# A change to a kernel

A Trainium2 kernel in Tile. Each change is traced through the code before it is run; then its result is given, and at the end why.

## The inputs

From the reference program:

~~~python
D_MODEL = 1024
BATCH = 1
SEQ = 1024
DEPTH = 2
CHUNK = 64
Q_BLOCK = 128
N_MIXERS = 2
ATTN_HEADS = 8
ATTN_HEAD_DIM = D_MODEL // (2 * ATTN_HEADS)
ATTN_V_DIM = 2 * ATTN_HEAD_DIM
ROPE_THETA = 10000.0
LAMBDA_STD = 0.1
D_RNN = D_MODEL
RG_BLOCK = 256
RG_HEADS = D_RNN // RG_BLOCK
CONV_WIDTH = 4
RG_C = 8.0
D_FF = 4 * D_MODEL
NORM_EPS = 1e-6
SUBLN_EPS = 1e-5
kernel_name = "hybrid_diffattn_rglru_streaming"
_first_inputs = setup_inputs
_narrow_inputs = setup_inputs
~~~

The reference program's inputs, by name, type and shape:

~~~text
x: float32 [1, 1024, 1024]
mix_norm_g: float32 [2, 1024]
mlp_norm_g: float32 [2, 1024]
attn_w_qkv: float32 [1, 1024, 3072]
attn_w_o: float32 [1, 1024, 1024]
attn_lq1: float32 [1, 64]
attn_lk1: float32 [1, 64]
attn_lq2: float32 [1, 64]
attn_lk2: float32 [1, 64]
attn_subln_g: float32 [1, 128]
rec_w_x: float32 [1, 1024, 1024]
rec_w_y: float32 [1, 1024, 1024]
rec_conv_w: float32 [1, 4, 1024]
rec_conv_b: float32 [1, 1024]
rec_w_a: float32 [1, 4, 256, 256]
rec_b_a: float32 [1, 1024]
rec_w_i: float32 [1, 4, 256, 256]
rec_b_i: float32 [1, 1024]
rec_lambda: float32 [1, 1024]
rec_w_o: float32 [1, 1024, 1024]
mlp_w1: float32 [2, 1024, 4096]
mlp_w2: float32 [2, 4096, 1024]
final_norm_g: float32 [1024]
~~~

## The kernel

This version passes the check below.

~~~python
import math
from contextlib import ExitStack
import numpy as np
import concourse.bass as bass
import concourse.tile as tile
from concourse import mybir
from concourse.masks import make_identity
F32 = mybir.dt.float32
F32R = mybir.dt.float32r
AF = mybir.ActivationFunctionType
ALU = mybir.AluOpType
AX = mybir.AxisListType
P = 128
D = 1024
S = 1024
NK = D // P
NT = S // P
H = 8
HD = 64
DFF = 4096
CH = 512
EPS = 1e-6
SUBLN_EPS = 1e-5
LAMBDA_INIT = 0.8 - 0.6 * math.exp(-0.3 * 0)
NEG = -3.0e38
def rope_tables():
    inv = np.float32(1.0) / np.power(10000.0, np.arange(0, HD, 2) / HD).astype(np.float32)
    ang = np.arange(S, dtype=np.float32)[:, None] * inv[None, :]
    cos = np.cos(ang.astype(np.float64)).astype(np.float32).T
    sin = np.sin(ang.astype(np.float64)).astype(np.float32).T
    c = np.concatenate([cos, cos, cos, cos], axis=0)
    s = np.concatenate([-sin, sin, -sin, sin], axis=0)
    return np.ascontiguousarray(c), np.ascontiguousarray(s)
class Trunk:
    def __init__(self, ctx, tc, ins, out):
        self.tc, self.nc, self.ins, self.out = tc, tc.nc, ins, out
        self.const = ctx.enter_context(tc.tile_pool(name="const", bufs=1))
        self.big = ctx.enter_context(tc.tile_pool(name="big", bufs=1))
        self.small = ctx.enter_context(tc.tile_pool(name="small", bufs=4))
        self.dram = ctx.enter_context(tc.tile_pool(name="dram", bufs=1, space=bass.MemoryType.DRAM))
        self.ps = ctx.enter_context(tc.tile_pool(name="ps", bufs=1, space=bass.MemoryType.PSUM))
        self.ps1 = ctx.enter_context(tc.tile_pool(name="ps1", bufs=2, space=bass.MemoryType.PSUM))
        self.n = 0
        self.turn = 0
        self.w_lo = None
    def t4(self, name, dt=F32, shape=(P, 1024), tag="T"):
        self.n += 1
        return self.big.tile(list(shape), dt, tag=tag, name=f"{name}_{self.n}", bufs=BUFS[tag])
    def raw(self, src, shape):
        t = self.t4("raw", F32, shape, "R")
        self.nc.sync.dma_start(out=t, in_=src)
        return t
    def sm(self, name, w, bufs=4):
        return self.small.tile([P, w], F32, tag=name, name=name, bufs=bufs)
    def acc2(self):
        self.n += 1
        return self.ps.tile([P, 1024], F32, tag="S", name=f"acc_{self.n}", bufs=2)
    def accg(self):
        self.n += 1
        return self.ps.tile([P, 512], F32, tag="G", name=f"acg_{self.n}", bufs=2)
    def acc1(self):
        self.n += 1
        return self.ps1.tile([P, 512], F32, tag="B", name=f"acb_{self.n}")
    def split(self, src, shape, name, tag="T", hi_eng=None, lo_eng=None):
        nc = self.nc
        hi = self.t4(name + "h", F32R, shape, tag)
        lo = self.t4(name + "l", F32R, shape, tag)
        if hi_eng is None:
            nc.scalar.activation(out=hi, in_=src, func=AF.Copy)
        else:
            hi_eng.tensor_copy(out=hi, in_=src)
        (lo_eng or nc.vector).tensor_tensor(out=lo, in0=src, in1=hi.bitcast(F32), op=ALU.subtract)
        return hi, lo
    def mm3(self, out, lh, ll, rh, rl, start, stop):
        mm = self.nc.tensor.matmul
        mm(out, lh, rh, start=start, stop=False)
        mm(out, lh, rl, start=False, stop=False)
        mm(out, ll, rh, start=False, stop=stop)
    def w_cols(self, w, c0):
        raw = self.raw(w[:, c0 : c0 + P].rearrange("(k p) m -> p k m", p=P), (P, NK, P))
        return self.split(raw, (P, NK, P), "w", "W", lo_eng=self.w_lo)
    def setup(self):
        nc, ins, c = self.nc, self.ins, self.const
        self.ident = c.tile([P, P], F32, name="ident")
        make_identity(nc, self.ident)
        self.ones = c.tile([P, 1], F32, name="ones")
        nc.vector.memset(self.ones, 1.0)
        self.mhalf = c.tile([P, NT], F32, name="mhalf")
        nc.vector.memset(self.mhalf, -0.5)
        warm = c.tile([P, 1], F32, name="warm")
        nc.scalar.activation(out=warm, in_=self.ones, func=AF.Square)
    def load_columns(self, names, part):
        nc, ins, c = self.nc, self.ins, self.const
        rows = self.t4("rows", F32, (P, P))
        at = 0
        for name in names:
            src = ins[name]
            src = src.rearrange("o a (k p) -> (o a k) p", p=P) if len(src.shape) == 3 else src.rearrange("a (k p) -> (a k) p", p=P)
            n = src.shape[0]
            nc.sync.dma_start(out=rows[at : at + n], in_=src)
            self.col[name] = (part, at)
            at += n
        ps = self.acc1()
        nc.tensor.transpose(ps[:, :at], rows[:at], self.ident[:at, :at])
        cols = c.tile([P, at], F32, name=f"cols{part}")
        nc.vector.tensor_copy(out=cols, in_=ps[:, :at])
        self.cols.append(cols)
    def vec(self, name, k, n=1):
        part, at = self.col[name]
        return self.cols[part][:, at + k : at + k + n]
    def lambda_full(self):
        nc, ins = self.nc, self.ins
        l4 = self.t4("l4", F32, (P, 4, HD))
        for i, n in enumerate(("attn_lq1", "attn_lk1", "attn_lq2", "attn_lk2")):
            nc.sync.dma_start(out=l4[:, i, :], in_=ins[n].to_broadcast([P, HD]))
        pr = self.t4("lpr", F32, (P, 2, HD))
        nc.vector.tensor_tensor(out=pr, in0=l4[:, 0::2, :], in1=l4[:, 1::2, :], op=ALU.mult)
        sm = self.sm("lsum", 2, 1)
        nc.vector.tensor_reduce(out=sm, in_=pr, axis=AX.X, op=ALU.add)
        base = self.sm("lbase", 2, 1)
        nc.vector.memset(base, math.e)
        ex = self.sm("lexp", 2, 1)
        nc.gpsimd.tensor_tensor(out=ex, in0=base, in1=sm, op=ALU.pow)
        self.neglam = self.const.tile([P, 1], F32, name="neglam")
        nc.vector.scalar_tensor_tensor(out=self.neglam, in0=ex[:, 1:2], scalar=LAMBDA_INIT, in1=ex[:, 0:1],
                                       op0=ALU.subtract, op1=ALU.subtract)
    def rsqrt_small(self, src, scale, eps, w):
        nc = self.nc
        ms = self.sm("ms", w)
        nc.vector.tensor_scalar(out=ms, in0=src, scalar1=scale, scalar2=eps, op0=ALU.mult, op1=ALU.add)
        r = self.sm("rstd", w)
        nc.gpsimd.tensor_tensor(out=r, in0=ms, in1=self.mhalf[:, :w], op=ALU.pow)
        return r
    def load_rows(self, t, tag):
        xt = self.t4("xt", tag=tag)
        self.nc.sync.dma_start(out=xt, in_=self.ins["x"][0][t * P : (t + 1) * P, :])
        return xt
    def turn_rows(self, t, xt):
        nc = self.nc
        ts = slice(t * P, (t + 1) * P)
        mid = self.t4("xm", F32, (P, 4, P))
        kept = self.t4("xk", F32, (P, NK, P))
        for half, ps in ((0, self.acc2()), (4, self.accg())):
            for k in range(4):
                nc.tensor.transpose(ps[:, k * P : (k + 1) * P], xt[:, (half + k) * P : (half + k + 1) * P], self.ident)
            for k in range(4):
                src, g = ps[:, k * P : (k + 1) * P], self.vec("mix_norm_g", half + k)
                hi, lo = self.xg[half + k][0][:, ts], self.xg[half + k][1][:, ts]
                if half == 0:
                    nc.vector.tensor_scalar(out=hi, in0=src, scalar1=g, scalar2=None, op0=ALU.mult)
                    nc.vector.scalar_tensor_tensor(out=lo, in0=src, scalar=g, in1=hi.bitcast(F32), op0=ALU.mult, op1=ALU.subtract)
                else:
                    m = mid[:, k, :]
                    nc.scalar.activation(out=m, in_=src, func=AF.Copy, scale=g)
                    nc.scalar.activation(out=hi, in_=m, func=AF.Copy)
                    nc.gpsimd.tensor_tensor(out=lo, in0=m, in1=hi.bitcast(F32), op=ALU.subtract)
            nc.vector.tensor_copy(out=kept[:, half : half + 4, :], in_=ps.rearrange("p (k c) -> p k c", c=P)[:, 0:4, :])
        nc.sync.dma_start(out=self.xT.rearrange("(k p) c -> p k c", p=P)[:, :, ts], in_=kept)
    def row_stats(self, t, xt):
        nc = self.nc
        sq = self.t4("xsq")
        nc.scalar.activation(out=sq, in_=xt, func=AF.Square, accum_out=self.ss[:, t : t + 1])
        ms = self.sm("ms", 1)
        nc.vector.tensor_scalar(out=ms, in0=self.ss[:, t : t + 1], scalar1=1.0 / D, scalar2=EPS, op0=ALU.mult, op1=ALU.add)
        nc.gpsimd.tensor_tensor(out=self.rs[:, t : t + 1], in0=ms, in1=self.mhalf[:, :1], op=ALU.pow)
    def scaled_split(self, src, col, hi, lo):
        nc = self.nc
        nc.scalar.activation(out=hi, in_=src, func=AF.Copy, scale=col)
        nc.vector.scalar_tensor_tensor(out=lo, in0=src, scalar=col, in1=hi.bitcast(F32), op0=ALU.mult, op1=ALU.subtract)
    def norm_begin(self):
        self.new_xg = [None] * NK
        self.ssacc = None
    def norm_block(self, k, x, gname, g0):
        nc = self.nc
        hi, lo = self.t4("xgh", F32R), self.t4("xgl", F32R)
        self.scaled_split(x, self.vec(gname, g0 + k), hi, lo)
        self.new_xg[k] = (hi, lo)
        if self.ssacc is None:
            self.ssacc = self.t4("ssacc")
            nc.scalar.activation(out=self.ssacc, in_=x, func=AF.Square)
        else:
            sq = self.t4("sq")
            nc.scalar.activation(out=sq, in_=x, func=AF.Square)
            nc.vector.tensor_tensor(out=self.ssacc, in0=self.ssacc, in1=sq, op=ALU.add)
    def parts_begin(self):
        self.sx, self.z = [None] * 4, [None] * NK
        self.xD = [self.dram.tile([P, S], F32, name=f"x{self.n}_{m}") for m in range(NK)]
        self.ssacc = None
    def parts_block(self, k, gname, g0):
        nc = self.nc
        x = self.x[k]
        nc.sync.dma_start(out=self.xD[k], in_=x)
        z = self.z[k] = self.t4("z")
        nc.scalar.activation(out=z, in_=x, func=AF.Copy, scale=self.vec(gname, g0 + k))
        if self.ssacc is None:
            self.ssacc = self.t4("ssacc")
            nc.scalar.activation(out=self.ssacc, in_=x, func=AF.Square)
        else:
            sq = self.t4("sq")
            nc.scalar.activation(out=sq, in_=x, func=AF.Square)
            nc.gpsimd.tensor_tensor(out=self.ssacc, in0=self.ssacc, in1=sq, op=ALU.add)
        i = k % 4
        b, d = self.z[i], self.z[i + 4]
        if b is None or d is None:
            return
        l, r = slice(0, CH), slice(CH, S)
        t12, t34 = self.t4("t12"), self.t4("t34")
        sub = lambda out, x, y: nc.vector.tensor_tensor(out=out, in0=x, in1=y, op=ALU.subtract)
        sub(t12[:, l], b[:, r], b[:, l])
        sub(t12[:, r], d[:, r], t12[:, l])
        sub(t34[:, l], d[:, r], b[:, r])
        sub(t34[:, r], t12[:, r], d[:, l])
        b11 = self.t4("b11", F32R, (P, 2, CH))
        nc.scalar.activation(out=b11[:, 0], in_=b[:, l], func=AF.Copy)
        nc.vector.tensor_tensor(out=b11[:, 1], in0=b[:, l], in1=b11[:, 0].bitcast(F32), op=ALU.subtract)
        h2, l2 = self.split(d, (P, S), "b2", lo_eng=nc.gpsimd)
        h12, l12 = self.split(t12, (P, S), "t12")
        h34, l34 = self.split(t34, (P, S), "t34")
        self.sx[i] = {"B11": (b11[:, 0], b11[:, 1]), "B21": (h2[:, l], l2[:, l]), "B22": (h2[:, r], l2[:, r]),
                      "T1": (h12[:, l], l12[:, l]), "T2": (h12[:, r], l12[:, r]),
                      "T3": (h34[:, l], l34[:, l]), "T4": (h34[:, r], l34[:, r])}
    def spread(self, r):
        nc = self.nc
        rb = self.t4("rstdb")
        for half in range(2):
            pb = self.acc1()
            for j in range(4):
                t = half * 4 + j
                nc.tensor.matmul(pb[:, j * P : (j + 1) * P], r[:, t : t + 1].to_broadcast([P, P]), self.ident,
                                 start=True, stop=True)
            nc.scalar.activation(out=rb[:, half * CH : (half + 1) * CH], in_=pb, func=AF.Copy)
        return rb
    def norm_later(self):
        nc = self.nc
        ssacc = self.ssacc
        got, cols = [], []
        def columns():
            ps = self.acc1()
            for j in range(NT):
                nc.tensor.matmul(ps[:, j : j + 1], ssacc[:, j * P : (j + 1) * P], self.ones, start=True, stop=True)
            cols.append(self.rsqrt_small(ps[:, :NT], 1.0 / D, EPS, NT))
        def get():
            if not got:
                if not cols:
                    columns()
                got.append(self.spread(cols[0]))
            return got[0]
        get.columns = columns
        return get
    def gemm_steps(self, w, xs, sel, evict, tag=None):
        wh, wl = w
        n = len(xs)
        mm = self.nc.tensor.matmul
        if tag is None:
            self.turn += 1
            tag = "SSG"[self.turn % 3]
        if tag == "S":
            groups = [(self.acc2(), slice(0, S))]
        else:
            groups = [(self.accg(), slice(half * CH, (half + 1) * CH)) for half in range(2)]
        for ps, span in groups:
            parts = [(slice(c - span.start, c - span.start + CH), slice(c, c + CH)) for c in range(span.start, span.stop, CH)]
            for k, (xh, xl) in enumerate(xs):
                a, b = wh[:, k, sel], wl[:, k, sel]
                for pc, cs in parts:
                    mm(ps[:, pc], a, xh[:, cs], start=(k == 0), stop=False)
                    mm(ps[:, pc], a, xl[:, cs], start=False, stop=False)
                for pc, cs in parts:
                    mm(ps[:, pc], b, xh[:, cs], start=False, stop=(k == n - 1))
                if k == n - 1:
                    evict(span, ps)
                yield len(parts)
    def gemm_block(self, w, xs, sel, evict):
        for _ in self.gemm_steps(w, xs, sel, evict):
            pass
    def proj_block(self, w, c0, evict):
        self.gemm_block(self.w_cols(w, c0), self.xg, slice(0, P), evict)
    def load_and_project_v(self):
        nc, w = self.nc, self.ins["attn_w_qkv"][0]
        self.xg = [(self.t4("xgh", F32R), self.t4("xgl", F32R)) for _ in range(NK)]
        self.oT = [[self.dram.tile([P, S], F32, name=f"o{p}T{h}") for p in "hl"] for h in range(H - 1)]
        self.xT = self.dram.tile([D, S], F32, name="xT")
        self.ss = self.const.tile([P, NT], F32, name="ss0")
        self.rs = self.const.tile([P, NT], F32, name="rs0")
        self.v = []
        for c in range(2):
            parts = []
            if c == 0:
                rows = [self.load_rows(0, "T")]
            raws = []
            for k2 in range(NK // 2):
                if c == 0 and k2 == 3:
                    rows.append(self.load_rows(1, "T"))
                raws.append(self.raw(w[k2 * 256 : (k2 + 1) * 256, 2 * D + c * CH : 2 * D + (c + 1) * CH]
                                     .rearrange("(k p) m -> p k m", p=P), (P, 2, CH)))
            if c == 0:
                parts.append(self.split(raws[0], (P, 2, CH), "wv", lo_eng=nc.gpsimd))
                self.turn_rows(0, rows[0])
            for k2 in range(len(parts), NK // 2):
                parts.append(self.split(raws[k2], (P, 2, CH), "wv", lo_eng=nc.gpsimd if c else nc.vector))
            if c == 0:
                self.turn_rows(1, rows[1])
            vt = [self.t4("v", F32, (P, 2, CH)) for _ in range(NT // 2)]
            for t in range(NT):
                ts = slice(t * P, (t + 1) * P)
                ps = self.acc1()
                if c == 0 and t + 2 < NT:
                    rows.append(self.load_rows(t + 2, "R"))
                for k in range(NK):
                    wh, wl = parts[k // 2]
                    xh, xl = self.xg[k]
                    self.mm3(ps, xh[:, ts], xl[:, ts], wh[:, k % 2, :], wl[:, k % 2, :], k == 0, k == NK - 1)
                if c == 0:
                    if t + 2 < NT:
                        self.turn_rows(t + 2, rows[t + 2])
                    self.row_stats(t, rows[t])
                nc.scalar.activation(out=vt[t // 2][:, t % 2, :], in_=ps, func=AF.Copy, scale=self.rs[:, t : t + 1])
            self.v.append(vt)
    def load_rope(self):
        nc = self.nc
        cos, sin = rope_tables()
        self.cos, self.sin = self.t4("cos"), self.t4("sin")
        nc.sync.dma_start(out=self.cos, in_=nc.inline_tensor(cos, name="rope_cos").ap())
        nc.sync.dma_start(out=self.sin, in_=nc.inline_tensor(sin, name="rope_sin").ap())
        rb = self.spread(self.rs)
        nc.vector.tensor_tensor(out=self.cos, in0=self.cos, in1=rb, op=ALU.mult)
        nc.gpsimd.tensor_tensor(out=self.sin, in0=self.sin, in1=rb, op=ALU.mult)
    def swap_halves(self, q):
        sw = self.t4("sw")
        for d in range(4):
            s = d ^ 1
            self.nc.sync.dma_start(out=sw[d * 32 : d * 32 + 32], in_=q[s * 32 : s * 32 + 32])
        return sw
    def rope(self, q, sw, then):
        nc = self.nc
        self.idle.tensor_tensor(out=q, in0=q, in1=self.cos, op=ALU.mult)
        nc.gpsimd.tensor_tensor(out=sw, in0=sw, in1=self.sin, op=ALU.mult)
        def add():
            nc.vector.tensor_tensor(out=q, in0=q, in1=sw, op=ALU.add)
            then()
        self.later(R1, add)
    def stack_q(self, q):
        nc = self.nc
        qs = [self.t4("qs", F32R), self.t4("qs", F32R)]
        for c, (a, b) in enumerate(ROWS):
            nc.vector.tensor_copy(out=qs[c][a], in_=q[a])
        for c, (a, b) in enumerate(ROWS):
            self.idle.tensor_tensor(out=qs[c][b], in0=q[a], in1=qs[c][a].bitcast(F32), op=ALU.subtract)
        return qs
    def stack_k(self, k):
        nc = self.nc
        k1 = self.t4("k1", F32R)
        nc.vector.tensor_copy(out=k1, in_=k)
        k2 = [self.t4("k2", F32R), self.t4("k2", F32R)]
        for c, (a, b) in enumerate(ROWS):
            nc.vector.tensor_copy(out=k2[c][b], in_=k1[a].bitcast(F32))
        for c, (a, b) in enumerate(ROWS):
            self.idle.tensor_tensor(out=k2[c][a], in0=k[a], in1=k1[a].bitcast(F32), op=ALU.subtract)
        return k1, k2
    def proj_steps(self, h, kind, w, tag):
        t = self.t4(kind)
        scale = HD ** -0.5 if kind == "q" else 1.0
        def evict(cs, ps):
            self.nc.scalar.activation(out=t[:, cs], in_=ps, func=AF.Copy, scale=scale)
        yield from self.gemm_steps(w, self.xg, slice(0, P), evict, tag)
        sw = self.swap_halves(t)
        def stack():
            if kind == "q":
                self.qk[h][0] = self.stack_q(t)
            else:
                self.qk[h][1:] = self.stack_k(t)
        self.later(R0, lambda: self.rope(t, sw, stack))
    def scores(self, h, i):
        nc = self.nc
        n = (i + 1) * P
        qs, k1, k2 = self.qk[h]
        sums = self.sm("sums", 2)
        nmax = self.sm("nmax", 2)
        p = [self.t4("p"), self.t4("p")]
        cols = slice(i * P, (i + 1) * P)
        def products(c, out):
            rows = slice(c * HD, (c + 1) * HD)
            for c0 in range(0, n, CH):
                c1 = min(n, c0 + CH)
                nc.tensor.matmul(out[:, c0:c1], qs[c][:, cols], k2[c][:, c0:c1], start=True, stop=False)
                nc.tensor.matmul(out[:, c0:c1], qs[c][rows, cols], k1[rows, c0:c1], start=False, stop=True)
        def exps(c, src):
            nc.scalar.activation(out=p[c][:, :n], in_=src, func=AF.Exp, bias=nmax[:, c : c + 1],
                                 accum_out=sums[:, c : c + 1])
        if n <= CH:
            ps = self.acc2().rearrange("p (c n) -> p c n", c=2)
            for c in range(2):
                products(c, ps[:, c, :])
            nc.vector.memset(ps[0:64, :, n - 64 : n], NEG)
            nc.vector.tensor_reduce(out=nmax, in_=ps[:, :, :n], axis=AX.X, op=ALU.max, negate=True)
            second = lambda: exps(1, ps[:, 1, :n])
            exps(0, ps[:, 0, :n])
        else:
            pss = []
            for c in range(2):
                ps = self.acc2()
                products(c, ps)
                nc.vector.memset(ps[0:64, n - 64 : n], NEG)
                nc.vector.tensor_reduce(out=nmax[:, c : c + 1], in_=ps[:, :n], axis=AX.X, op=ALU.max, negate=True)
                pss.append(ps)
            second = lambda: exps(1, pss[1][:, :n])
            exps(0, pss[0][:, :n])
        return p, sums, second
    def combine(self, i, p, sums):
        nc = self.nc
        n = (i + 1) * P
        r = self.sm("rsum", 2, 8)
        nc.vector.reciprocal(out=r, in_=sums)
        f = self.sm("fac", 1)
        nc.vector.scalar_tensor_tensor(out=f, in0=sums[:, 0:1], scalar=r[:, 1:2], in1=self.neglam, op0=ALU.mult, op1=ALU.mult)
        nc.vector.scalar_tensor_tensor(out=p[0][:, :n], in0=p[1][:, :n], scalar=f, in1=p[0][:, :n], op0=ALU.mult, op1=ALU.add)
        return p[0], r
    def keys_first(self, i, a):
        nc = self.nc
        aT = self.t4("aT")
        outs = []
        for j0 in range(0, i + 1, 4):
            j1 = min(i + 1, j0 + 4)
            ps = self.acc1()
            for j in range(j0, j1):
                nc.tensor.transpose(ps[:, (j - j0) * P : (j - j0 + 1) * P], a[:, j * P : (j + 1) * P], self.ident)
            outs.append((aT[:, j0 * P : j1 * P], ps[:, : (j1 - j0) * P]))
        return aT, outs
    def weighted(self, h, i, aT, r, o4, ss):
        nc = self.nc
        ps = self.acc1()
        v = self.v[h // 4]
        e = slice((h % 4) * P, (h % 4 + 1) * P)
        for j in range(i + 1):
            nc.tensor.matmul(ps[:, :P], aT[:, j * P : (j + 1) * P], v[j // 2][:, j % 2, e], start=(j == 0), stop=(j == i))
        nc.scalar.activation(out=o4[:, i % 4, :], in_=ps[:, :P], func=AF.Copy, scale=r[:, 0:1])
        sq = self.sm("osq", P, 2)
        nc.scalar.activation(out=sq, in_=o4[:, i % 4, :], func=AF.Square, accum_out=ss[:, i % 4 : i % 4 + 1])
    def subln(self, o4, ss):
        r = self.rsqrt_small(ss, 1.0 / P, SUBLN_EPS, 4)
        self.nc.gpsimd.tensor_tensor(out=o4, in0=o4, in1=r[:, :, None].to_broadcast([P, 4, P]), op=ALU.mult)
    def turn_out(self, h, g, o4, o):
        nc = self.nc
        ps = self.acc1()
        for j in range(4):
            nc.tensor.transpose(ps[:, j * P : (j + 1) * P], o4[:, j, :], self.ident)
        cs = slice(g * CH, (g + 1) * CH)
        if o is not None:
            self.scaled_split(ps, self.g08, o[0][:, cs], o[1][:, cs])
        else:
            t, both = self.t4("ot", F32, (P, CH)), self.t4("ohl", F32R, (P, 2, CH))
            nc.scalar.activation(out=t, in_=ps, func=AF.Copy, scale=self.g08)
            def parts():
                nc.vector.tensor_copy(out=both[:, 0, :], in_=t)
                nc.gpsimd.tensor_tensor(out=both[:, 1, :], in0=t, in1=both[:, 0, :].bitcast(F32), op=ALU.subtract)
                for p in range(2):
                    nc.sync.dma_start(out=self.oT[h][p][:, cs], in_=both[:, p, :].bitcast(F32))
            self.later(R3, parts)
    def later(self, us, fn):
        if self.slot is None:
            fn()
            return
        s = self.slot
        while us > 0:
            us -= 2.8 + 0.65 * ORDER[s % NT]
            s += 1
        self.tasks.setdefault(s, []).append(fn)
    def attention(self):
        nc, w = self.nc, self.ins["attn_w_qkv"][0]
        self.qk = [[None, None, None] for _ in range(H)]
        self.w_lo = nc.gpsimd
        o = [None] * H
        wo = self.ins["attn_w_o"][0]
        blocks = [(h, kind) for h in range(H) for kind in "qk"]
        def w_proj(b):
            h, kind = blocks[b]
            return self.w_cols(w, (D if kind == "k" else 0) + h * P)
        def halves(h):
            parts = []
            for p in range(2):
                t = self.t4("o", F32R)
                nc.sync.dma_start(out=t.bitcast(F32), in_=self.oT[h][p])
                parts.append(t)
            return parts
        def ahead(steps, at, box, load):
            for n, step in enumerate(steps):
                if n == at:
                    box.append(load())
                yield step
        def fills():
            box = [w_proj(2)]
            first = []
            for b in range(2, len(blocks)):
                load = (lambda: w_proj(b + 1)) if b + 1 < len(blocks) else (lambda: self.w_out(wo, 0, 4, 0))
                if b in OLOAD:
                    first += [halves(h) for h in OLOAD[b]]
                yield from ahead(self.proj_steps(*blocks[b], box.pop(0), "G"), 5, box, load)
            self.x = []
            for m in range(NK):
                at = 3 if m % 2 == 1 and m < NK - 1 else -1
                wt = box[0] if m % 2 == 0 else box.pop(0)
                was = self.raw(self.xT[m * P : (m + 1) * P, :], (P, S))
                self.x.append(self.t4("x"))
                yield from ahead(self.out_block(first, wt, m, m % 2, False, None, "G"), at, box, lambda: self.w_out(wo, 0, 4, (m + 1) * P))
                y = self.x[m]
                self.later(1, lambda y=y, was=was: nc.gpsimd.tensor_tensor(out=y, in0=y, in1=was, op=ALU.add))
        self.slot = None
        self.idle = nc.vector
        for b in range(2):
            for _ in self.proj_steps(*blocks[b], w_proj(b), "S"):
                pass
        self.idle = nc.gpsimd
        fill = fills()
        done = 0
        def fill_to(n):
            nonlocal done
            while done < n:
                step = next(fill, None)
                if step is None:
                    break
                done += step
        rate = (FILL_TOTAL - FILL_LEAD - FILL_KEEP) / H
        fill_to(FILL_LEAD)
        self.tasks = {}
        work = {}
        LT, LW, LO = LAGS
        os = []
        s = -1
        with self.tc.manual_schedule(engines={EPE, EACT, EDVE, EPOOL}):
            while s + 1 < H * NT or work or self.tasks:
                s += 1
                self.slot = s
                h, pos = divmod(s, NT)
                i = ORDER[pos]
                def run(part):
                    f = (sum(map(sum, FILL_PART[:pos])) + sum(FILL_PART[pos][:part])) / sum(map(sum, FILL_PART))
                    if h < H:
                        fill_to(FILL_LEAD + rate * (h + f))
                    else:
                        fill_to(FILL_TOTAL - FILL_KEEP + FILL_KEEP * (3 * pos + part) / (3 * LO))
                os += [halves(g) for g in LATE.get(s - (H - 1) * NT, ())]
                exp2 = None
                if h < H:
                    if pos == 0:
                        if h == H - 1:
                            o[h] = [self.t4("oh", F32R), self.t4("ol", F32R)]
                        o4 = [self.t4("o4", F32, (P, 4, P)) for _ in range(2)]
                        ss = [self.sm("oss", 4) for _ in range(2)]
                    p, sums, exp2 = self.scores(h, i)
                    work[s] = [h, i, p, sums, o4[i // 4], ss[i // 4]]
                for fn in self.tasks.pop(s, ()):
                    fn()
                assert s not in self.tasks
                if exp2:
                    exp2()
                run(1)
                if s - LW in work:
                    wk = work.pop(s - LW)
                    self.weighted(*wk)
                    if wk[1] % 4 == 3:
                        self.later(1, lambda wk=wk: self.subln(wk[4], wk[5]))
                        self.later(R2, lambda wk=wk: self.turn_out(wk[0], wk[1] // 4, wk[4], o[wk[0]]))
                run(2)
                if s - LT in work:
                    wk = work[s - LT]
                    wk[2], outs = self.keys_first(wk[1], wk[2])
                    for dst, src in outs:
                        nc.scalar.activation(out=dst, in_=src, func=AF.Copy)
                run(3)
                if s in work:
                    wk = work[s]
                    wk[2], wk[3] = self.combine(wk[1], wk[2], wk[3])
            self.slot = None
            for _ in fill:
                pass
        self.os = os + [halves(h) for h in range(4 + len(os), H - 1)] + [o[H - 1]]
        self.w_lo = None
    def w_out(self, w, r0, nb, c0):
        width = 1024 // nb
        raw = self.raw(w[r0 : r0 + nb * P, c0 : c0 + width].rearrange("(k p) m -> p k m", p=P), (P, nb, width))
        return self.split(raw, (P, nb, width), "wo", "W", lo_eng=self.w_lo)
    def out_block(self, blocks, wt, m, j, add=True, done=None, tag=None):
        nc = self.nc
        def evict(cs, ps):
            if add:
                nc.vector.tensor_tensor(out=self.x[m][:, cs], in0=self.x[m][:, cs], in1=ps, op=ALU.add)
            else:
                nc.scalar.activation(out=self.x[m][:, cs], in_=ps, func=AF.Copy)
        yield from self.gemm_steps(wt, blocks, slice(j * P, (j + 1) * P), evict, tag)
        if done is not None:
            done(m)
    def out_group(self, blocks, w, r0, done=None, order=tuple(range(NK)), first=None, beside=()):
        nb = len(blocks)
        per = NK // nb
        wt = {} if first is None else {order[0] // per: first}
        beside = iter(beside)
        for m in order:
            g = m // per
            if g not in wt:
                wt[g] = self.w_out(w, r0, nb, g * per * P)
            for _ in self.out_block(blocks, wt[g], m, m % per, done=done):
                pass
            next(beside, lambda: None)()
    def pair_weights(self, w1, i):
        nc = self.nc
        top, low = (self.raw(w1[:, c : c + P].rearrange("(k p) m -> p k m", p=P), (P, NK, P)) for c in (i * P, DFF // 2 + i * P))
        a, b = slice(0, 4), slice(4, 8)
        s12, s34 = self.t4("s12", F32, (P, NK, P)), self.t4("s34", F32, (P, NK, P))
        sub = lambda out, x, y, op=ALU.subtract: nc.vector.tensor_tensor(out=out, in0=x, in1=y, op=op)
        th, tl = self.split(top, (P, NK, P), "wt", "W" if i else "T", lo_eng=nc.gpsimd)
        sub(s12[:, a], low[:, a], low[:, b], ALU.add)
        sub(s12[:, b], s12[:, a], top[:, a])
        sub(s34[:, a], top[:, a], low[:, a])
        sub(s34[:, b], top[:, b], s12[:, b])
        lw = self.t4("wl", F32R, (P, 2, 4, P))
        nc.scalar.activation(out=lw[:, 0], in_=low[:, b], func=AF.Copy)
        nc.vector.tensor_tensor(out=lw[:, 1], in0=low[:, b], in1=lw[:, 0].bitcast(F32), op=ALU.subtract)
        h12, l12 = self.split(s12, (P, NK, P), "ws")
        h34, l34 = self.split(s34, (P, NK, P), "ws")
        return {"A11": (th[:, a], tl[:, a]), "A12": (th[:, b], tl[:, b]), "A22": (lw[:, 0], lw[:, 1]),
                "S1": (h12[:, a], l12[:, a]), "S2": (h12[:, b], l12[:, b]),
                "S3": (h34[:, a], l34[:, a]), "S4": (h34[:, b], l34[:, b])}
    def hidden_pair(self, w, i, rb, before):
        nc = self.nc
        mm = nc.tensor.matmul
        steps = (("A11", "B11"), ("A12", "B21"), ("S2", "T2"), ("S3", "T3"), ("S1", "T1"), ("S4", "B22"), ("A22", "T4"))
        p1, p2, p4 = self.acc1(), self.accg(), self.accg()
        p67, p53 = self.acc2(), self.acc2()
        l, r = slice(0, CH), slice(CH, S)
        banks = (p1, p2, p67[:, l], p67[:, r], p53[:, l], p53[:, r], p4)
        def product(n, k, first, last):
            a, b = steps[n]
            (ah, al), (bh, bl) = w[a], self.sx[k][b]
            mm(banks[n], ah[:, k], bh, start=first, stop=False)
            mm(banks[n], ah[:, k], bl, start=False, stop=False)
            mm(banks[n], al[:, k], bh, start=False, stop=last)
        def add(out, x, y, op=ALU.add):
            nc.vector.tensor_tensor(out=out, in0=x, in1=y, op=op)
        t = self.t4("mt")
        top, low = self.t4("ct"), self.t4("cl")
        u2, u3 = t[:, l], t[:, r]
        def done(n):
            if n == 0:
                nc.scalar.activation(out=u2, in_=p1, func=AF.Copy)
            elif n == 1:
                add(top[:, l], u2, p2)
            elif n == 2:
                add(u2, u2, banks[2])
            elif n == 3:
                add(u3, u2, banks[3])
            elif n == 4:
                add(top[:, r], u2, banks[4])
                add(low[:, r], u3, banks[4])
            elif n == 5:
                add(top[:, r], top[:, r], banks[5])
            else:
                add(low[:, l], u3, p4, ALU.subtract)
        for n in range(7):
            for k in range(4):
                product(n, k, k == 0, k == 3)
            done(n)
            if n in before:
                before[n]()
        def finish():
            for c in (top, low):
                nc.gpsimd.tensor_tensor(out=c, in0=c, in1=rb(), op=ALU.mult)
            for c, b in ((top, i), (low, i + 16)):
                nc.scalar.activation(out=c, in_=c, func=AF.Relu)
                nc.scalar.activation(out=c, in_=c, func=AF.Square)
                nc.sync.dma_start(out=self.hid[b], in_=c)
        return finish
    def hidden_load(self, hs, b):
        hs.append(self.split(self.raw(self.hid[b], (P, S)), (P, S), "h", lo_eng=self.nc.gpsimd if b % 2 else self.nc.vector))
    def mlp_first(self, layer):
        self.w = self.pair_weights(self.ins["mlp_w1"][layer], 0)
    def mlp(self, layer, done, last):
        nc = self.nc
        w1, w2 = self.ins["mlp_w1"][layer], self.ins["mlp_w2"][layer]
        rb = self.norm_later()
        self.hid = [self.dram.tile([P, S], F32, name=f"hid{layer}_{b}") for b in range(DFF // P)]
        hs = []
        for i in range(16):
            now = self.w
            if i + 1 < 16:
                self.w = self.pair_weights(w1, i + 1)
            else:
                for b in range(GROUPS[0][0], sum(GROUPS[0])):
                    self.hidden_load(hs, b)
                first = self.w_out(w2, GROUPS[0][0] * P, GROUPS[0][1], 0)
            before = {RB_AT[0]: rb.columns, RB_AT[1]: finish} if i == 1 else {}
            finish = self.hidden_pair(now, i, rb, before)
            if i:
                finish()
        self.x = []
        def load_x(n):
            for m in range(len(self.x), min(n, NK)):
                self.x.append(self.t4("x"))
                nc.sync.dma_start(out=self.x[m], in_=self.xD[m])
        load_x(2)
        for g, (b0, nb) in enumerate(GROUPS):
            now, hs = hs, []
            if g + 1 < len(GROUPS):
                nxt = [lambda b=b, hs=hs: self.hidden_load(hs, b) for b in range(GROUPS[g + 1][0], sum(GROUPS[g + 1]))]
                if g == 0:
                    nxt = [lambda m=m, f=f: (load_x(m + 3), f()) for m, f in enumerate(nxt)]
                self.out_group(now, w2, b0 * P, first=first, beside=nxt)
            elif last:
                self.final_group(now, w2, b0 * P)
            else:
                self.out_group(now, w2, b0 * P, done)
            first = None
    def final_group(self, hs, w, r0):
        nc = self.nc
        gb = self.raw(self.ins["final_norm_g"][None, :].to_broadcast([P, D]), (P, D))
        ws = []
        for f in range(4):
            raw = self.raw(w[r0 + f * P : r0 + (f + 1) * P, :], (P, D))
            ws.append(self.split(raw, (P, D), "w2"))
        def turned(t):
            a = self.t4("xn")
            for k0 in (0, 4):
                ps = self.accg()
                for k in range(4):
                    nc.tensor.transpose(ps[:, k * P : (k + 1) * P], self.x[k0 + k][:, t * P : (t + 1) * P], self.ident)
                nc.scalar.activation(out=a[:, k0 * P : (k0 + 4) * P], in_=ps, func=AF.Copy)
            return a
        xn = []
        for t in range(NT):
            ts = slice(t * P, (t + 1) * P)
            if t + 1 < NT:
                ps = self.acc2()
                parts = [(slice(c, c + CH), ps[:, c : c + CH]) for c in (0, CH)]
            else:
                parts = [(slice(a, b), bank()[:, : b - a]) for a, b, bank in zip(TAIL, TAIL[1:], (self.acc1, self.acc1, self.accg, self.accg))]
            for cs, ps in parts:
                for f in range(4):
                    self.mm3(ps, hs[f][0][:, ts], hs[f][1][:, ts], ws[f][0][:, cs], ws[f][1][:, cs], f == 0, f == 3)
            if t == 0:
                xn.append(turned(0))
            if t + 1 < NT:
                xn.append(turned(t + 1))
            y, sq = self.t4("fy"), self.t4("fsq")
            ss = self.sm("fss", len(parts))
            for c, (cs, ps) in enumerate(parts):
                nc.vector.tensor_tensor(out=xn[t][:, cs], in0=xn[t][:, cs], in1=ps, op=ALU.add)
                nc.scalar.activation(out=sq[:, cs], in_=xn[t][:, cs], func=AF.Square, accum_out=ss[:, c : c + 1])
                nc.vector.tensor_tensor(out=y[:, cs], in0=xn[t][:, cs], in1=gb[:, cs], op=ALU.mult)
            st = self.sm("fst", 1)
            nc.vector.tensor_reduce(out=st, in_=ss, axis=AX.X, op=ALU.add)
            r = self.rsqrt_small(st, 1.0 / D, EPS, 1)
            for c in range(2):
                cs = slice(c * CH, (c + 1) * CH)
                if c:
                    nc.scalar.activation(out=y[:, cs], in_=y[:, cs], func=AF.Copy, scale=r)
                else:
                    nc.vector.tensor_scalar(out=y[:, cs], in0=y[:, cs], scalar1=r, scalar2=None, op0=ALU.mult)
                (nc.sync if c == 0 else nc.scalar).dma_start(out=self.out[0, ts, cs], in_=y[:, cs])
    def rec_constants(self):
        nc = self.nc
        lam = self.vec("rec_lambda", 0, 8)
        neg = self.sm("rc_n", 8, 1)
        nc.vector.tensor_scalar(out=neg, in0=lam, scalar1=-1.0, scalar2=None, op0=ALU.mult)
        na = self.sm("rc_a", 8, 1)
        nc.vector.tensor_tensor(out=na, in0=lam, in1=neg, op=ALU.min)
        base = self.sm("rc_b", 8, 1)
        nc.vector.memset(base, math.e)
        e = self.sm("rc_e", 8, 1)
        nc.gpsimd.tensor_tensor(out=e, in0=base, in1=na, op=ALU.pow)
        d = self.sm("rc_d", 8, 1)
        nc.vector.tensor_scalar(out=d, in0=e, scalar1=2.0, scalar2=None, op0=ALU.add)
        nc.vector.reciprocal(out=d, in_=d)
        z = self.sm("rc_z", 8, 1)
        nc.vector.tensor_tensor(out=z, in0=e, in1=d, op=ALU.mult)
        z2 = self.sm("rc_z2", 8, 1)
        nc.vector.tensor_tensor(out=z2, in0=z, in1=z, op=ALU.mult)
        s = self.sm("rc_s", 8, 1)
        nc.vector.tensor_scalar(out=s, in0=z2, scalar1=1.0 / 21, scalar2=None, op0=ALU.mult)
        for m in range(19, 1, -2):
            nc.vector.scalar_tensor_tensor(out=s, in0=s, scalar=1.0 / m, in1=z2, op0=ALU.add, op1=ALU.mult)
        nc.vector.scalar_tensor_tensor(out=s, in0=s, scalar=1.0, in1=z, op0=ALU.add, op1=ALU.mult)
        mx = self.sm("rc_m", 8, 1)
        nc.vector.tensor_scalar(out=mx, in0=neg, scalar1=0.0, scalar2=4.0, op0=ALU.max, op1=ALU.mult)
        self.sp4 = self.const.tile([P, 8], F32, name="sp4")
        nc.vector.scalar_tensor_tensor(out=self.sp4, in0=s, scalar=8.0, in1=mx, op0=ALU.mult, op1=ALU.add)
        self.nsp8 = self.const.tile([P, 8], F32, name="nsp8")
        nc.vector.tensor_scalar(out=self.nsp8, in0=self.sp4, scalar1=-2.0, scalar2=None, op0=ALU.mult)
    def conv(self, wx, c, rb):
        nc = self.nc
        xp = self.t4("xp")
        def evict(cs, ps):
            nc.vector.tensor_tensor(out=xp[:, cs], in0=ps, in1=rb()[:, cs], op=ALU.mult)
        self.proj_block(wx, c * P, evict)
        xb = self.t4("xb")
        cw = lambda i: self.vec("rec_conv_w", i * 8 + c)
        nc.scalar.activation(out=xb, in_=xp, func=AF.Identity, scale=cw(3), bias=self.vec("rec_conv_b", c))
        for i in range(3):
            d = 3 - i
            nc.vector.scalar_tensor_tensor(out=xb[:, d:], in0=xp[:, : S - d], scalar=cw(i), in1=xb[:, d:],
                                           op0=ALU.mult, op1=ALU.add)
        return xb, self.split(xb, (P, S), "xb", lo_eng=nc.vector if c % 2 else nc.gpsimd)
    def gelu2(self, wy, c, rb):
        nc = self.nc
        y = self.t4("y")
        def evict(cs, ps):
            nc.vector.tensor_tensor(out=y[:, cs], in0=ps, in1=rb()[:, cs], op=ALU.mult)
        self.proj_block(wy, c * P, evict)
        t = self.t4("gt")
        nc.scalar.activation(out=t, in_=y, func=AF.Square)
        nc.gpsimd.tensor_scalar(out=t, in0=t, scalar1=0.044715, scalar2=1.0, op0=ALU.mult, op1=ALU.add)
        nc.gpsimd.tensor_tensor(out=t, in0=t, in1=y, op=ALU.mult)
        nc.scalar.activation(out=t, in_=t, func=AF.Tanh, scale=math.sqrt(2.0 / math.pi))
        nc.vector.scalar_tensor_tensor(out=y, in0=t, scalar=1.0, in1=y, op0=ALU.add, op1=ALU.mult)
        return y
    def gate(self, w, g, xs, sel, name, b):
        nc = self.nc
        t = self.t4(name)
        def evict(cs, ps):
            nc.scalar.activation(out=t[:, cs], in_=ps, func=AF.Sigmoid, bias=b)
        self.gemm_block((w[0][:, g], w[1][:, g]), xs, sel, evict)
        return t
    def lru(self, r, ig, c, xb):
        nc = self.nc
        T = self.t4("T")
        nc.scalar.activation(out=T, in_=r, func=AF.Tanh, scale=self.sp4[:, c : c + 1])
        nc.scalar.activation(out=r, in_=r, func=AF.Exp, scale=self.nsp8[:, c : c + 1])
        nc.gpsimd.tensor_scalar(out=r, in0=r, scalar1=0.5, scalar2=0.5, op0=ALU.mult, op1=ALU.add)
        w = self.t4("w")
        nc.vector.scalar_tensor_tensor(out=w, in0=T, scalar=1.0, in1=r, op0=ALU.add, op1=ALU.mult)
        nc.vector.scalar_tensor_tensor(out=w, in0=w, scalar=2.0, in1=r, op0=ALU.subtract, op1=ALU.mult)
        nc.scalar.activation(out=r, in_=T, func=AF.Sqrt, scale=4.0)
        nc.vector.scalar_tensor_tensor(out=T, in0=T, scalar=1.0, in1=w, op0=ALU.subtract, op1=ALU.mult)
        nc.gpsimd.tensor_tensor(out=ig, in0=ig, in1=xb, op=ALU.mult)
        nc.vector.scalar_tensor_tensor(out=r, in0=r, scalar=-1.0, in1=w, op0=ALU.mult, op1=ALU.mult)
        nc.vector.tensor_tensor(out=r, in0=r, in1=ig, op=ALU.mult)
        nc.vector.tensor_tensor_scan(out=w, data0=T, data1=r, initial=0.0, op0=ALU.mult, op1=ALU.add)
        return w
    def recurrent(self, done):
        nc, ins = self.nc, self.ins
        wx, wy, wo = ins["rec_w_x"][0], ins["rec_w_y"][0], ins["rec_w_o"][0]
        self.xg = self.new_xg
        self.w_lo = nc.gpsimd
        rb = self.norm_later()
        ys = []
        for n in range(4):
            rg = self.t4("raw", F32, (P, 2, 2, 256), "R")
            for gi, g in enumerate(("rec_w_a", "rec_w_i")):
                nc.sync.dma_start(out=rg[:, gi], in_=ins[g][0, n].rearrange("(k p) m -> p k m", p=P))
            wg = self.split(rg, (P, 2, 2, 256), "wg")
            xbs, xss, gates, parts, hs = [], [], [], [], []
            def lrus(at, n, only=None):
                for j in range(2) if only is None else (only,):
                    if LRU_AT[n][j] == at:
                        hs.append(self.lru(*parts[j]))
            for j in range(2):
                xb, xs = self.conv(wx, 2 * n + j, rb)
                xbs.append(xb)
                xss.append(xs)
            gates.append(self.gelu2(wy, 2 * n, rb))
            for j in range(2):
                c = 2 * n + j
                sel = slice(j * P, (j + 1) * P)
                r = self.gate(wg, 0, xss, sel, "r", self.vec("rec_b_a", c))
                ig = self.gate(wg, 1, xss, sel, "ig", self.vec("rec_b_i", c))
                parts.append((r, ig, c, xbs[j]))
                lrus("A", n, j)
            lrus("B", n)
            gates.append(self.gelu2(wy, 2 * n + 1, rb))
            lrus("C", n)
            for k, many in OUT_AT[n]:
                self.out_group(sum(ys[k : k + many], []), wo, k * 256)
            lrus("D", n)
            ys.append([])
            for j in range(2):
                nc.vector.scalar_tensor_tensor(out=hs[j], in0=gates[j], scalar=0.5, in1=hs[j], op0=ALU.mult, op1=ALU.mult)
                ys[n].append(self.split(hs[j], (P, S), "ys", lo_eng=nc.gpsimd))
        k, many = OUT_AT[4]
        self.out_group(sum(ys[k : k + many], []), wo, k * 256, done, beside=[lambda: self.mlp_first(1)])
        self.w_lo = None
    def run(self, ctx):
        nc, tc = self.nc, self.tc
        self.setup()
        self.col, self.cols = {}, []
        self.load_columns(("mix_norm_g",), 0)
        self.load_and_project_v()
        self.load_columns(("mlp_norm_g", "rec_conv_w", "rec_conv_b", "rec_b_a", "rec_b_i", "rec_lambda", "attn_subln_g"), 1)
        self.g08 = self.const.tile([P, 1], F32, name="g08")
        self.nc.vector.tensor_scalar(out=self.g08, in0=self.vec("attn_subln_g", 0), scalar1=1.0 - LAMBDA_INIT,
                                     scalar2=None, op0=ALU.mult)
        self.lambda_full()
        self.load_rope()
        self.rec_constants()
        self.attention()
        wo = self.ins["attn_w_o"][0]
        self.parts_begin()
        self.mlp_first(0)
        self.out_group(self.os, wo, 512, lambda m: self.parts_block(m, "mlp_norm_g", 0), ORDER_A)
        def to_rec(m):
            if m == 0:
                self.norm_begin()
            self.norm_block(m, self.x[m], "mix_norm_g", 8)
        self.mlp(0, to_rec, False)
        def to_mlp(m):
            if m == 0:
                self.parts_begin()
            self.parts_block(m, "mlp_norm_g", 8)
        self.recurrent(to_mlp)
        self.mlp(1, None, True)
R0, R1, R2 = (3, 8, 13)
R3 = 3
LAGS = (1, 2, 4)
FILL_PART = [(1.24, 1.17, 0.33), (0.74, 1.39, 0.4), (0.52, 1.0, 0.14), (0.74, 1.26, 0.4), (0.74, 1.0, 0.56), (0.79, 0.94, 0.37), (0.89, 1.18, 0.4), (1.04, 1.23, 0.4)]
ORDER = (4, 5, 6, 7, 0, 1, 2, 3)
ROWS = ((slice(0, HD), slice(HD, P)), (slice(HD, P), slice(0, HD)))
EPE, EACT, EDVE, EPOOL = (getattr(mybir.EngineType, e) for e in ("PE", "Activation", "DVE", "Pool"))
FILL_TOTAL, FILL_LEAD, FILL_KEEP = (288, 30, 10)
OLOAD = {13: (0,), 14: (1, 2), 15: (3,)}
LRU_AT = ('BB', 'DD', 'AB', 'BB')
ORDER_A = (0, 1, 4, 5, 2, 3, 6, 7)
OUT_AT = ((), ((0, 1),), (), ((1, 1),), (2, 2))
LATE = {7: (4,)}
TAIL = (0, CH, 768, S)
RB_AT = (0, 2)
GROUPS = ((0, 4), (4, 8), (16, 8), (24, 8), (12, 4))
BUFS = {"R": 4, "W": 4, "T": 46}
_INS = ["x", "mix_norm_g", "mlp_norm_g", "attn_w_qkv", "attn_w_o", "attn_lq1", "attn_lk1", "attn_lq2", "attn_lk2",
        "attn_subln_g", "rec_w_x", "rec_w_y", "rec_conv_w", "rec_conv_b", "rec_w_a", "rec_b_a", "rec_w_i", "rec_b_i",
        "rec_lambda", "rec_w_o", "mlp_w1", "mlp_w2", "final_norm_g"]
def build(tc, ins, out):
    with ExitStack() as ctx:
        Trunk(ctx, tc, ins, out).run(ctx)
def kernel(**inputs):
    import concourse.bacc as bacc
    from concourse.bass_utils import run_bass_kernel_spmd
    nc = bacc.Bacc("TRN2", target_bir_lowering=False, num_devices=1, dynamic_dma_scratch_size=1024)
    arrays, ins = {}, {}
    for name in _INS:
        a = np.ascontiguousarray(inputs[name])
        arrays[f"in_{name}_dram"] = a
        ins[name] = nc.dram_tensor(f"in_{name}_dram", a.shape, mybir.dt.from_np(a.dtype), kind="ExternalInput").ap()
    out = nc.dram_tensor("out_dram", (1, S, D), F32, kind="ExternalOutput").ap()
    with tile.TileContext(nc, schedule_with_timeline_sim=True) as tc:
        build(tc, ins, out)
    r = run_bass_kernel_spmd(nc, [arrays], core_ids=[0])
    return r.results[0]["out_dram"]
~~~

## The check

Each version is built for the chip and then run in the instruction-level simulator with its race detector on. The run must end, and the outputs must be finite and agree with the reference within bounds. A version can fail by a data race, a semaphore race, a deadlock, NaN or inf, wrong values, a read of memory that it has not written, or a refusal by the build. The simulator fills memory that was never written with NaN and refuses most reads of bytes that still belong to an earlier tile. Tile gives a tile its slot at its first write; tiles of one tag take their slots in the order in which the code first writes them, while other ready work may be reordered; a deadlock over slots is found when the kernel is built.

## Change 1, to the kernel above

~~~diff
--- before.py
+++ after.py
@@ -339,8 +339,18 @@
             nc.vector.tensor_tensor(out=q, in0=q, in1=sw, op=ALU.add)
             then()
         self.later(R1, add)
-    def stack_q(self, q):
-        nc = self.nc
+    def zero_rows(self):
+        nc = self.nc
+        self.qz = []
+        for n in range(2):
+            pair = [self.t4("qz", F32R) for c in range(2)]
+            for c, (a, b) in enumerate(ROWS):
+                nc.gpsimd.memset(pair[c][b].bitcast(F32), 0.0)
+            self.qz.append(pair)
+    def stack_q(self, q, h):
+        nc = self.nc
+        for c, (a, b) in enumerate(ROWS):
+            nc.scalar.activation(out=self.qz[h % 2][c][a], in_=q[a], func=AF.Copy)
         qs = [self.t4("qs", F32R), self.t4("qs", F32R)]
         for c, (a, b) in enumerate(ROWS):
             nc.vector.tensor_copy(out=qs[c][a], in_=q[a])
@@ -366,7 +376,7 @@
         sw = self.swap_halves(t)
         def stack():
             if kind == "q":
-                self.qk[h][0] = self.stack_q(t)
+                self.qk[h][0] = self.stack_q(t, h)
             else:
                 self.qk[h][1:] = self.stack_k(t)
         self.later(R0, lambda: self.rope(t, sw, stack))
@@ -379,11 +389,10 @@
         p = [self.t4("p"), self.t4("p")]
         cols = slice(i * P, (i + 1) * P)
         def products(c, out):
-            rows = slice(c * HD, (c + 1) * HD)
             for c0 in range(0, n, CH):
                 c1 = min(n, c0 + CH)
                 nc.tensor.matmul(out[:, c0:c1], qs[c][:, cols], k2[c][:, c0:c1], start=True, stop=False)
-                nc.tensor.matmul(out[:, c0:c1], qs[c][rows, cols], k1[rows, c0:c1], start=False, stop=True)
+                nc.tensor.matmul(out[:, c0:c1], self.qz[h % 2][c][:, cols], k1[:, c0:c1], start=False, stop=True)
         def exps(c, src):
             nc.scalar.activation(out=p[c][:, :n], in_=src, func=AF.Exp, bias=nmax[:, c : c + 1],
                                  accum_out=sums[:, c : c + 1])
@@ -888,6 +897,7 @@
                                      scalar2=None, op0=ALU.mult)
         self.lambda_full()
         self.load_rope()
+        self.zero_rows()
         self.rec_constants()
         self.attention()
         wo = self.ins["attn_w_o"][0]
~~~

### Trace

**Step 1. Hunks.**
- `zero_rows` makes four `[P,1024]` F32R tiles in tag "T" (`qz`, two parities by two components) and has Pool zero the `b` rows.
- `stack_q(q, h)` adds two ScalarE copies of `q[a]` into `qz[h % 2][c][a]`.
- `proj_steps` passes `h`.
- `scores` drops the 64-row second matmul for a 128-row one, `qz[h % 2][c]` by `k1`.
- `run` calls `zero_rows` after `load_rope`.

**Step 2. Arithmetic of the new matmul.** For c=0, ROWS gives a = 0:64 and b = 64:128; c=1 is mirrored. `qz[..][c]` holds rounded q on a and 0.0 on b, and `k1` is finite on all 128 rows. The added products are zero, so the sum equals the old 64-row sum. Same PSUM region, same start/stop flags. The operand is written on all rows before its first read: b by the memset, a by the copies before `self.qk[h][0]` is set. Values hold.

**Step 3. Operand legality.** Pool memsets SBUF through `bitcast(F32)`, and ScalarE writes F32R as in `split`. An F32 write into an F32R matmul operand already occurs in `halves` (`out=t.bitcast(F32)`), though by DMA. The Trainium skill does not say whether a memset is treated differently, so a small build risk remains.

**Step 4. Does head h+2 overwrite `qz[h % 2]` before head h's last scores are traced?** A projection block is 16 units, the rate is (288-30-10)/8 = 31 per head, and FILL_PART sums to 18.87.
- Head 2's q ends at unit 48. `run(2)` at slot 4 gives 30 + 31·11.07/18.87 = 48.19, so it registers at slot 4. R0=3: 3-2.8-3.45 < 0, slot 6. R1=8: 8-4.1-4.75 < 0, slot 8. Head 0's last scores are at slot 7: safe by one slot.
- Head 4: unit 112 falls at position 5 of head 2, rope at position 6, stack at slot 24. Head 2 ends at 23.
- Head 7: unit 208 falls at position 6 of head 5 (slot 46), rope 47, stack 49. Head 5 ends at 47.

Order in the trace is right, and Tile orders the WAR accesses. No stale data here.

**Step 5. Who releases the four tiles?** They are read until head 7's scores, so they hold four of `BUFS["T"] = 46` slots for nearly all of attention, where engine order is fixed by `manual_schedule`. `qs` is still allocated and read, so nothing is given back. Does the rest fit in 42?

**Step 6. Early count, slot 6.** Fixed: xg 16, v 8, cos/sin 2, qz 4 = 30. Dynamic at `exp2`: qk of heads 0 and 1 (10), t and sw of q2 (2), o4 (1), p0(5), p0(6), p1(6), aT(4) = 17. That is 47, one over. It is not yet a deadlock: PE is not behind ScalarE here, and `weighted` for slot 4 frees aT(4). Later writes in this slot are served similarly by the transposes, by `combine`, and by slot 7's scores, which free head 0's five tiles. A count over 46 alone is therefore insufficient; a point where every release is itself blocked is needed.

**Step 7. Head 5, slots 40 to 44.** OLOAD adds `halves`: two tiles at block 13, four at block 14 (unit 192, `run(2)` of slot 41). v's first half is dead after head 3. Fixed load: xg 16, v 4, cos/sin 2, halves 6, qz 4 = 32.

Tasks: k6 ends at unit 192 in slot 41, rope at 42, add and `stack_k` at 44. Head 4's second `turn_out` is registered at slot 41: 13-6.05-6.7 = 0.25, then slot 43, so it runs at 44, ahead of `stack_k` in the list. q7's t is first written at unit 200, in slot 43.

**Step 8. Slot 44 in order.** After `exps(0)` and once aT(42) is freed: fixed 32, qk5 5, qs6 2, t and sw of k6 2, t of q7 1, o4 of head 4 and of head 5 2, p0(43), p0(44) = 46.
- `turn_out`: the transposes free head 4's o4, and `add` on VectorE frees sw. ScalarE writes `ot`. Live 45. `ot` stays until `parts` at slot 46.
- `stack_k`: `k1` is written. Live 46.
- `k2[0]` is the 47th and `k2[1]` the 48th. VectorE stops at the copy into `k2[0]`.

**Step 9. Can anything release a slot now?**
- p0(43) needs `keys_first` for i=7, which takes two `acc1` banks of the two in "B". `weighted` for slot 42 holds one, and its eviction is on ScalarE behind `exp2` of slot 44, whose p[1] first write comes after `k2` in the tag's order. The second transpose group has no bank, so p0(43) stays.
- qk5 needs scores of slots 45 to 47, behind those transposes on PE.
- p0(44) waits for `combine`, on VectorE behind the blocked copy.
- t of k6 is still to be read by `stack_k`'s subtractions. t of q7 waits for its own stack at slot 49.
- xg needs the remaining q7/k7 projection; the halves are read only in the out blocks.

All paths return to the blocked write. Without `qz` the same point holds 42, and k1, k2, k2, p[1] fit under 46; the four new tiles remove exactly that margin.

**Step 10. Other places.** PSUM: no new bank. SBUF bytes: no growth, since tag "T" keeps 46 slots. The ScalarE copies read the same q that VectorE reads; nothing writes it between.

**Step 11. Weighing.** Values, bounds and ordering close. The slot count does not: four long-lived tiles in a pool already sized tightly lead to a cyclic wait around slot 44, met when the kernel is built. The count depends on Tile's release details, leaving some doubt. The forecast is a deadlock over slots of tag "T".

Verdict before the run: it deadlocks (chance of passing: 17 in 100).

### Result

The version deadlocked.

~~~text
DeadlockException: Deadlock detected!
Tile raw_729_4634 (needed by I-4635, InstDMACopy from kernel.py::51) is waiting for a slot of tag 'R' of pool 'big' (bufs=4); all of that tag's slots are held by raw_651_4184, raw_677_4332, raw_709_4511, raw_717_4553.
Tile k2_624_4010 (needed by I-4014, InstTensorTensor from kernel.py::368) is waiting for a slot of tag 'T' of pool 'big' (bufs=46); all of that tag's slots are held by cos_119_959, k1_534_3503, k1_623_4008, k2_535_3505, k2_536_3506, k_550_3598, o4_569_3710, o_548_3594, o_549_3596, o_588_3824, o_589_3826, o_590_3828, o_591_3830, ot_621_4004, p_606_3923, p_617_3989, q_592_3832, qs_489_3238, qs_490_3239, qs_574_3735, qs_575_3736, qz_124_978, qz_125_979, qz_126_982, qz_127_983, sin_120_960, v_103_718, v_104_719, v_105_720, v_106_721, xgh_11_97, xgh_13_99, xgh_15_101, xgh_17_103, xgh_3_89, xgh_5_91 [cut]
Tile acb_629_4043 (needed by I-4044, InstMatmult from kernel.py::435) is waiting for a slot of tag 'B' of pool 'ps1' (bufs=2); all of that tag's slots are held by acb_626_4020, acb_628_4038.
If the tiles on a line above must be live at the same time, raise bufs= for their tag or give some of them another tag.
  line 951, in kernel: with tile.TileContext(nc, schedule_with_timeline_sim=True) as tc:
~~~

## Trying a fix

Step 9 found this fault: `k2_624` waits for tag 'T' (bufs=46) while `qz_124`, `qz_125`, `qz_126` and `qz_127` hold four slots, beside `ot_621`, `p_606` and `p_617`; `acb_626` and `acb_628` hold both 'B' banks. The operand needs only one 128-column block per `scores` call.

~~~diff
--- before.py
+++ after.py
@@ -344,12 +344,10 @@
         self.qz = []
         for n in range(2):
-            pair = [self.t4("qz", F32R) for c in range(2)]
+            pair = [self.const.tile([P, P], F32R, name=f"qz{n}{c}") for c in range(2)]
             for c, (a, b) in enumerate(ROWS):
-                nc.gpsimd.memset(pair[c][b].bitcast(F32), 0.0)
+                nc.vector.tensor_scalar(out=pair[c][b], in0=self.ident[b], scalar1=0.0, scalar2=None, op0=ALU.mult)
             self.qz.append(pair)
-    def stack_q(self, q, h):
-        nc = self.nc
-        for c, (a, b) in enumerate(ROWS):
-            nc.scalar.activation(out=self.qz[h % 2][c][a], in_=q[a], func=AF.Copy)
+    def stack_q(self, q):
+        nc = self.nc
         qs = [self.t4("qs", F32R), self.t4("qs", F32R)]
         for c, (a, b) in enumerate(ROWS):
@@ -377,5 +375,5 @@
         def stack():
             if kind == "q":
-                self.qk[h][0] = self.stack_q(t, h)
+                self.qk[h][0] = self.stack_q(t)
             else:
                 self.qk[h][1:] = self.stack_k(t)
@@ -389,9 +387,12 @@
         p = [self.t4("p"), self.t4("p")]
         cols = slice(i * P, (i + 1) * P)
+        qz = self.qz[i % 2]
+        for c, (a, b) in enumerate(ROWS):
+            nc.vector.tensor_copy(out=qz[c][a], in_=qs[c][a, cols].bitcast(F32))
         def products(c, out):
             for c0 in range(0, n, CH):
                 c1 = min(n, c0 + CH)
                 nc.tensor.matmul(out[:, c0:c1], qs[c][:, cols], k2[c][:, c0:c1], start=True, stop=False)
-                nc.tensor.matmul(out[:, c0:c1], self.qz[h % 2][c][:, cols], k1[:, c0:c1], start=False, stop=True)
+                nc.tensor.matmul(out[:, c0:c1], qz[c], k1[:, c0:c1], start=False, stop=True)
         def exps(c, src):
             nc.scalar.activation(out=p[c][:, :n], in_=src, func=AF.Exp, bias=nmax[:, c : c + 1],
~~~

Tag 'T' returns to its old load, and the 128-row product with zero rows stays. Four 512-byte tiles add 2 KiB per partition to `const`; the pools' counted total then stays near 222 KiB of 224 KiB, scratch excluded. `ORDER` alternates parity, so a pair is rewritten two slots later. TensorE now waits on VectorE's copies behind the previous `combine`, a possible new cycle. Zeros written directly as F32R lessen step 3's build risk. The space total and that wait remain the doubts. Chance of passing: 80 in 100.

The patched version passed the check.

The pass confirms that the build orders the attention with the four `qz` tiles out of tag "T", that `const` has room, and that the copies bring no deadlock. It does not show whether the memset would have passed, as that line was replaced too; the patched version was not run on a chip. The patch cures the fault and keeps the 128-row product with zero rows. It gives up whole-row `qz`: each `scores` call adds two VectorE copies that TensorE waits for.

## Why change 1 failed

The rule, from the message: where all of a tag's slots are held, a first write waits until one is released, and the build finds a deadlock when every such release itself waits behind that write. A full tag alone is no fault. Before the change there was no `qz`: tag "T" held 42 with `k1` written in slot 44 and 45 after both `k2` and `p[1]`, so one slot of 46 stayed free.

On a chip. The build stops while the instructions are being ordered, so no program exists and nothing reaches a chip.

The trace in hindsight. The forecast was right. Steps 8 and 9 decided it: slot 44, 46 live, `k2[0]` the 47th, and the "B" banks closing the cycle, which agrees with the lines that the message prints. Step 9's "k1, k2, k2, p[1] fit under 46" counts k1 twice: 42 already includes it, so the total is 45. With `qz` the need comes to 49, three too many. Step 8 stops VectorE at the copy; the message names I-4014, the subtraction, and does not show whether the copy waits too. Step 3's doubt about a memset into F32R is not settled, since the patched version writes its zeros with `tensor_scalar` straight into F32R. Step 5 says that all four `qz` tiles are read until head 7's scores; the even pair, `qz[0]`, is last read by head 6's, which changes nothing at slot 44. The trace did not mention the wait on tag "R", which likely follows from the same blockage; it is gone in the patched version.

To carry over. When a change adds long-lived tiles to a tag whose slots are nearly all used, count the live tiles at the tightest step, then check whether every release there waits behind the blocked write, PSUM banks included.
